# A change to a kernel

A Trainium2 kernel in Tile. Each change is traced through the code before it is run; then its result is given, and at the end why.

## The inputs

From the reference program:

~~~python
D_MODEL = 2048
BATCH = 1
SEQ = 256
DEPTH = 1
D_HEAD = 128
NSA_HEADS = 8
NSA_KV_GROUPS = 2
NSA_Q_PER_KV = NSA_HEADS // NSA_KV_GROUPS
SB_HEADS = 8
MIX_WIDTH = (NSA_HEADS + SB_HEADS) * D_HEAD
NSA_KV_WIDTH = NSA_KV_GROUPS * D_HEAD
IN_WIDTHS = (NSA_HEADS * D_HEAD,) + (NSA_KV_WIDTH,) * 6 + (NSA_HEADS * 3,) + (SB_HEADS * D_HEAD,) * 3
IN_COLS = sum(IN_WIDTHS)
CMP_LEN = 32
CMP_STRIDE = 16
SEL_LEN = 64
SEL_TOPK = 16
WINDOW = 512
Q_BLOCK = 128
T5_BUCKETS = 32
T5_MAX_DIST = 128
N_MEM = 256
MEM_HEADS = 4
MEM_HEAD_DIM = 128
PEER_N_KEYS = 128
PEER_N_EXPERTS = PEER_N_KEYS * PEER_N_KEYS
PEER_HEADS = 8
PEER_TOPK = 16
PEER_D_KEY = 256
PEER_TOK_BLOCK = 128
RMS_EPS = 1e-6
NEG_INF = -1e30
BIG = 1e9
kernel_name = 'hybrid_nsa_stickbreak_peer'
_drawn_inputs = setup_inputs
def setup_inputs(seed: int = 0) -> dict:
    key = jax.random.key(seed)
    ks = jax.random.split(key, 24)
    def nrm(k, shape, scale):
        return jax.random.normal(k, shape, jnp.float32) * scale
    def gain(k, shape):
        return 1.0 + 0.02 * jax.random.normal(k, shape, jnp.float32)
    L = DEPTH
    return {
        'x': nrm(ks[0], (BATCH, SEQ, D_MODEL), 1.0),
        'mem': nrm(ks[1], (BATCH, N_MEM, D_MODEL), 1.0),
        't5_table': nrm(ks[2], (T5_BUCKETS, NSA_HEADS), 0.2),
        'norm_mix': gain(ks[3], (L, D_MODEL)),
        'w_in': nrm(ks[4], (L, D_MODEL, IN_COLS), D_MODEL ** -0.5),
        'cmp_pos_k': nrm(ks[5], (L, CMP_LEN, D_HEAD), 0.02),
        'cmp_w1_k': nrm(ks[6], (L, CMP_LEN * D_HEAD, D_HEAD), (CMP_LEN * D_HEAD) ** -0.5),
        'cmp_w2_k': nrm(ks[7], (L, D_HEAD, D_HEAD), D_HEAD ** -0.5),
        'cmp_pos_v': nrm(ks[8], (L, CMP_LEN, D_HEAD), 0.02),
        'cmp_w1_v': nrm(ks[9], (L, CMP_LEN * D_HEAD, D_HEAD), (CMP_LEN * D_HEAD) ** -0.5),
        'cmp_w2_v': nrm(ks[10], (L, D_HEAD, D_HEAD), D_HEAD ** -0.5),
        'w_out': nrm(ks[11], (L, MIX_WIDTH, D_MODEL), MIX_WIDTH ** -0.5),
        'norm_mem_q': gain(ks[12], (L, D_MODEL)),
        'norm_mem_kv': gain(ks[13], (L, D_MODEL)),
        'w_mem_q': nrm(ks[14], (L, D_MODEL, MEM_HEADS * MEM_HEAD_DIM), D_MODEL ** -0.5),
        'w_mem_k': nrm(ks[15], (L, D_MODEL, MEM_HEADS * MEM_HEAD_DIM), D_MODEL ** -0.5),
        'w_mem_v': nrm(ks[16], (L, D_MODEL, MEM_HEADS * MEM_HEAD_DIM), D_MODEL ** -0.5),
        'w_mem_o': nrm(ks[17], (L, MEM_HEADS * MEM_HEAD_DIM, D_MODEL), (MEM_HEADS * MEM_HEAD_DIM) ** -0.5),
        'norm_ffn': gain(ks[18], (L, D_MODEL)),
        'peer_w_q': nrm(ks[19], (L, D_MODEL, PEER_HEADS * PEER_D_KEY), D_MODEL ** -0.5),
        'peer_sub_keys': nrm(ks[20], (L, PEER_HEADS, 2, PEER_N_KEYS, PEER_D_KEY // 2), (PEER_D_KEY // 2) ** -0.5),
        'peer_u': nrm(ks[21], (L, PEER_N_EXPERTS, D_MODEL), D_MODEL ** -0.5),
        'peer_v': nrm(ks[22], (L, PEER_N_EXPERTS, D_MODEL), (PEER_HEADS * PEER_TOPK) ** -0.5),
        'norm_final': gain(ks[23], (D_MODEL,)),
    }
def setup_inputs(seed=0):
    import zlib
    import numpy as np
    out = dict(_drawn_inputs(seed))
    spreads = {}
    factors = {'norm_mix': 5.058,
     'cmp_pos_k': 8.0,
     'cmp_pos_v': 8.0,
     'norm_mem_q': 8.0,
     'norm_mem_kv': 8.0,
     'norm_ffn': 54.727,
     'norm_final': 8.292}
    for name, (base, spread) in spreads.items():
        noise = np.random.default_rng([zlib.crc32(name.encode()), seed]).standard_normal(out[name].shape)
        drawn = base * np.exp(spread * noise) if base else spread * noise
        out[name] = __import__('jax').numpy.asarray(drawn.astype(out[name].dtype))
    for name, factor in factors.items():
        out[name] = (out[name] * factor).astype(out[name].dtype)
    return out
~~~

## The kernel

This version passes the check below. Parts that the changes do not touch are left out, as marked.

~~~python
import math
from contextlib import ExitStack
import numpy as np
import concourse.bass as bass
import concourse.tile as tile
from concourse import mybir
F32 = mybir.dt.float32
F32R = mybir.dt.float32r
U32 = mybir.dt.uint32
BF16 = mybir.dt.bfloat16
SYNC = mybir.DependencyInfo(mybir.DependencyClass.Sync, mybir.DependencyReason.DATA)
AF = mybir.ActivationFunctionType
ALU = mybir.AluOpType
AX = mybir.AxisListType
T = 256
D = 2048
KD = D // 128
# ... lines 18 to 22 left out
HALF = 1024
# ... lines 24 to 41 stand in the diff
        self.nc.sync.dma_start(t, src)
        return t
    def split(self, src, eng=None):
        return self.parts(self.raw(src), eng)
    def parts(self, raw, eng=None):
        nc = self.nc
        hi = self.st.tile([128, HALF], F32R, tag="hi", name="hi", bufs=HI)
        nc.scalar.activation(hi, raw, AF.Copy)
        lo = self.st.tile([128, HALF], F32R, tag="lo", name="lo", bufs=LO)
        self.last_lo = (eng or nc.vector).tensor_tensor(out=lo, in0=raw, in1=hi.bitcast(F32), op=ALU.subtract)
        return hi, lo
    def scaled(self, raw, val):
        nc = self.nc
        hi = self.st.tile([128, HALF], F32R, tag="hi", name="hi", bufs=HI)
        nc.scalar.activation(hi, raw, AF.Copy, scale=val)
        lo = self.st.tile([128, HALF], F32R, tag="lo", name="lo", bufs=LO)
        self.last_lo = nc.vector.scalar_tensor_tensor(lo, raw, val, hi.bitcast(F32), op0=ALU.mult, op1=ALU.subtract)
        return hi, lo
    def fm_mm(self, ps, hi, lo, pair, ks, first, last, m=128):
        mm = self.nc.tensor.matmul
        for n, k in enumerate(ks):
            mm(ps, hi[:, n * m:(n + 1) * m], pair[:, k, :], start=first and n == 0, stop=False)
        for n, k in enumerate(ks):
            mm(ps[:, T:], lo[:, n * m:(n + 1) * m], pair[:, k, :T], start=False,
               stop=last and n == len(ks) - 1)
    def fm_short(self, ps, hi, lo, pair, ks, off):
        mm = self.nc.tensor.matmul
# ... lines 69 to 75 left out
    def fm_block(self, tiles, pair, engs=(None, None)):
        ps = self.acc([128, 2 * T])
        for hf in range(2):
# ... lines 79 to 82 left out
        ps = self.acc([128, T])
# ... lines 84 to 88 left out
    def join(self, ps, out):
        nc = self.nc
        nc.scalar.activation(out, ps[:, T:], AF.Copy)
        nc.vector.tensor_add(out, out, ps[:, :T])
    def acc(self, shape):
        return self.accp.tile(shape, F32, tag="acc", name="acc", bufs=3)
    def tm_block(self, tiles, pair, hook=None):
        mm = self.nc.tensor.matmul
        ps = [self.acc([128, 512]) for _ in range(2)]
# ... lines 98 to 129 left out
        ps = self.ps.tile([128, T], F32, tag=tag, name="ps_ssq", bufs=bufs)
        nc.tensor.matmul(ps, self.ones, ssq, start=True, stop=True)
# ... lines 132 to 144 left out
    def run(self):
        nc, tc, a = self.nc, self.tc, self.a
        with ExitStack() as top:
# ... lines 148 to 151 left out
            self.dram = enter(tc.tile_pool(name="dram", bufs=1, space=bass.MemoryType.DRAM))
            self.st = enter(tc.tile_pool(name="st", bufs=1))
            self.pb = enter(tc.tile_pool(name="pb", bufs=1))
            c = self.cst
            self.ident = c.tile([128, 128], F32, name="ident")
# ... lines 157 to 162 left out
            nc.gpsimd.dma_start(self.ident, a["ident"])
            nc.gpsimd.dma_start(self.iota, a["iota"][:, :16])
            nc.vector.memset(self.ones, 1.0)
# ... lines 166 to 171 stand in the diff
            self.peer()
    def front(self):
        nc, tc, a = self.nc, self.tc, self.a
        with ExitStack() as es:
            fp = es.enter_context(tc.tile_pool(name="fp", bufs=1))
            ps = es.enter_context(tc.tile_pool(name="fps", bufs=1, space=bass.MemoryType.PSUM))
# ... lines 178 to 201 left out
            xp = self.pb.tile([128, KD, 2 * T], F32R, tag="pairb", name="pair_x")
# ... lines 203 to 249 left out
            v_sb = fp.tile([128, 2, 1024], F32, tag="v_sb", name="v_sb")
# ... lines 251 to 257 stand in the diff
            def clear(after):
                if todo:
                    dst, n = todo.pop(0)
                    ins = nc.gpsimd.dma_start(dst, zero[:, :n])
                    tc.add_manual_dep(ins.ins, after.ins.name, SYNC, reason="not before there is room")
# ... lines 263 to 271 left out
            for h in range(8):
                qk = []
                for n in range(2):
                    p = self.fm_block(a["w_sb"][h, n], xp)
                    t = fp.tile([128, T], F32, tag="qk%d" % n, name="qk", bufs=2)
                    self.join(p, t)
# ... lines 278 to 284 stand in the diff
                nc.gpsimd.dma_start(hT[:, q * 4:(q + 1) * 4, :], a["xT"][:, q * 4:(q + 1) * 4, :])
            ssq = fp.tile([128, T], F32, tag="ssq", name="ssq_h")
            hp = self.pb.tile([128, KD, 2 * T], F32R, tag="pairb", name="pair_h")
            for b in range(KD):
# ... lines 289 to 312 left out
            self.x3 = self.pb.tile([128, KD, 2 * T], F32R, tag="pairb", name="pair_f")
# ... lines 314 to 328 left out
        for tb in range(2):
# ... lines 330 to 344 left out
        row = fp.tile([8, 512], F32, tag="p", name="row", bufs=2)
# ... lines 346 to 349 left out
        for tb in range(2):
            src = bass.AP(tensor=dr.tensor, offset=dr.offset + 128 - tb * 128, ap=[[1, 128], [512, 8], [1, T]])
            nc.gpsimd.dma_start(rev[:, tb], src)
        turn = fp.tile([128, 128], F32, tag="tri", name="turn")
        nc.gpsimd.dma_start(turn, a["turn"])
        self.late = fp.tile([128, 1], F32, name="late")
# ... lines 356 to 408 left out
        src = fp.tile([128, KD * 24], F32, tag="l", name="wg", bufs=2)
        nc.sync.dma_start(src, a["w_gate"])
        hi = self.st.tile([128, HALF], F32R, tag="hi", name="wgh", bufs=HI)[:, :KD * 24]
        nc.scalar.activation(hi, src, AF.Copy)
        lo = self.st.tile([128, HALF], F32R, tag="lo", name="wgl", bufs=LO)[:, :KD * 24]
        nc.vector.tensor_tensor(out=lo, in0=src, in1=hi.bitcast(F32), op=ALU.subtract)
        p = self.acc([24, 2 * T])
        self.fm_mm(p, hi, lo, xp, range(KD), True, True, m=24)
# ... lines 417 to 421 left out
        for tb in range(2):
# ... lines 423 to 441 left out
        nc, fp, ps = self.nc, self.fp, self.ps
# ... lines 443 to 460 left out
                pt = ps.tile([128, 512], F32, tag="tp", name="ps_t", bufs=1)
# ... lines 462 to 483 left out
        pt = ps.tile([16, 512], F32, tag="tp", name="ps_tc", bufs=1)
# ... lines 485 to 493 left out
        hi = op[:, hs, tq]
# ... lines 495 to 498 left out
        nc, fp, ps = self.nc, self.fp, self.ps
# ... lines 500 to 507 left out
        nc.scalar.activation(u, u, AF.Exp, scale=-1.0)
# ... lines 509 to 522 left out
        nc, fp, ps = self.nc, self.fp, self.ps
        pl = ps.tile([128, 2, T], F32, tag="lg", name="ps_ml", bufs=2)
        for tb in range(2):
            nc.tensor.matmul(pl[:, tb, :], qm[:, tb * 128:(tb + 1) * 128], kmT[:, h, :], start=True, stop=True)
        m = fp.tile([128, 2], F32, tag="mm", name="mm", bufs=2)
# ... lines 528 to 531 left out
        for tb in range(2):
# ... lines 533 to 535 left out
        for tb in range(2):
            nc.vector.tensor_scalar_mul(e[:, tb, :], e[:, tb, :], z[:, tb:tb + 1])
        pt = ps.tile([128, 512], F32, tag="tp", name="ps_mt", bufs=1)
# ... lines 539 to 549 left out
    def peer(self):
        nc, tc, a = self.nc, self.tc, self.a
        with ExitStack() as es:
            self.ba = ba = es.enter_context(tc.tile_pool(name="ba", bufs=1, reuse_waits="tile"))
            self.gw = es.enter_context(tc.tile_pool(name="gw", bufs=1, reuse_waits="tile"))
# ... lines 555 to 566 left out
            with ExitStack() as e2:
                ps = self.ps = e2.enter_context(tc.tile_pool(name="ups", bufs=2, reuse_waits="tile", space=bass.MemoryType.PSUM))
                pieces = []
                with tc.tile_pool(name="tk", bufs=1, reuse_waits="tile") as tk:
# ... lines 571 to 578 left out
                    whole = tk.tile([128, KD, T], F32, name="whole")
# ... lines 580 to 585 left out
                    for h in range(8):
# ... lines 587 to 592 left out
                        for p2 in range(2):
# ... lines 594 to 598 left out
                            else:
                                p = self.fm_block(a["w_pq"][2 * h + p2], self.x3)
                                self.join(p, q)
                            pq.append(q)
                            if pieces and (2 * h + p2) % 4 != 3:
                                pieces.pop(0)()
# ... lines 605 to 613 stand in the diff
                    assert c <= 8 * GROUP, c
                self.bb = bb = es.enter_context(tc.tile_pool(name="bb", bufs=1, reuse_waits="tile"))
                for b in range(8):
                    self.hidden_tile(bb)
                cl = self.cl = es.enter_context(tc.tile_pool(name="cl", bufs=1, reuse_waits="tile"))
                self.before = cl.tile([128, 128], BF16, name="before")
                src = self.gw.tile([128, T], F32, tag="a", name="before_f", bufs=2)[:, :128]
                nc.gpsimd.dma_start(src, a["before"])
                nc.vector.tensor_copy(self.before, src)
# ... lines 623 to 640 stand in the diff
                        self.table_read(t, g)
                        done.setdefault(c + 1, []).append((g, t))
                    self.u_chunk(c, c >= first)
                    for g, t in done.pop(c, []):
                        d = self.buf[g // GROUP][:, g % GROUP:g % GROUP + 4, :T]
# ... lines 646 to 666 stand in the diff
        nc = self.nc
        for q in range(4):
            xs = slice(q * 4, q * 4 + 4)
# ... lines 670 to 674 left out
        t = pool.tile([128, GROUP, W], F32, tag="hb", name="hb", bufs=8)
# ... lines 676 to 678 left out
    def table_read(self, dst, i):
        n = dst.shape[1]
        ins = self.nc.gpsimd.dma_start(dst, self.by_key[:, i * T:(i + n) * T].rearrange("j (i t) -> j i t", t=T))
        for old in self.spread.values():
            for w in old:
                self.tc.add_manual_dep(ins.ins, w.ins.name, SYNC, reason="gates of the table")
    def u_chunk(self, i, gated):
        nc, a = self.nc, self.a
        dst = self.buf[i // GROUP][:, i % GROUP, :T]
        p = self.fm_block(a["U"][i], self.x3)
        t = self.gw.tile([128, T], F32, tag="a", name="ut", bufs=2) if gated else dst
        self.join(p, t)
# ... lines 691 to 714 stand in the diff
            x = self.gw.tile([128, T], F32, tag="a", name="pairs", bufs=2)[:, :n].unsqueeze(1)
# ... lines 716 to 724 stand in the diff
                nc.tensor.matmul(p[:n, j, :], src[:, j, :], self.ones_b, start=True, stop=True)
            got["tot"] = tot = cl.tile([128, 4, 128], BF16, tag="tot", name="tot")
            nc.vector.tensor_copy(tot[:n, :k], p[:n, :k])
        def ranks(src, k):
            tot = got["tot"]
            p = got["p"] = pool.tile([128, 4, 128], F32, tag=tag, name="ps_rank", bufs=bufs)
            for j in range(k):
                nc.tensor.matmul(p[:, j, :n], self.before, src[:, j, :], start=True, stop=False)
# ... lines 733 to 763 stand in the diff
            self.written[part].append(ins)
            return ins
        return steps, [(lambda i=i: write(i)) for i in range(lo, hi)]
    def topk_pieces(self, h, tb, pq, sk):
        nc, tk = self.nc, self.tk
        st = {}
# ... lines 770 to 778 left out
            p = self.ps.tile([128, 2, 128], F32, tag="sc", name="ps_s")
# ... lines 780 to 854 left out
    def put_gate(self, h, tb, s):
        tc = self.tc
        ins = self.nc.gpsimd.indirect_dma_start(
            out=self.table, out_offset=bass.IndirectOffsetOnAxis(ap=self.place[tb][:, s:s + 1], axis=0),
            in_=self.total[tb][:, s:s + 1], in_offset=None, bounds_check=128 * 128 * T - 1, oob_is_err=False)
        tc.declare_no_dep(ins.ins, group="gates", reason="places of their own, or ordered by hand")
        tc.add_to_no_dep_group("gates", ins.ins)
        for w in self.spread.get((h - 1, tb), []):
            tc.add_manual_dep(ins.ins, w.ins.name, SYNC, reason="the same place")
# ... lines 864 to 871 stand in the diff
                      ((1, ALL, b[ALL] - 1, b[ALL]),),
# ... lines 873 to 876 left out
            wide, thin = (sorted(x) for x in kinds)
# ... lines 878 to 884 left out
    def after(self, ins, part):
        assert len(self.written[part]) == PARTS[part][1] - PARTS[part][0]
        for w in self.written[part]:
            self.tc.add_manual_dep(ins.ins, w.ins.name, SYNC, reason="rows of the lists")
    def listed(self, part, cls):
        n, r = CAPS[part][cls], BASE[part][cls]
        return self.rows[part][r:r + n * 128, :].rearrange("(k p) w -> p k w", p=128)
    def fetch(self, i):
        nc = self.nc
        part, cls, k = self.seq[i]
        if (part, cls) not in self.index:
            t = self.cl.tile([128, CAPS[part][cls]], U32, name="index%d%d" % (part, cls))
            ins = nc.gpsimd.dma_start(t.unsqueeze(2), self.listed(part, cls)[:, :, T:T + 1].bitcast(U32))
            self.after(ins, part)
            self.index[part, cls] = t
        raw = self.homes[i].tile([128, GROUP * W], F32, tag="hb", name="vrows", bufs=8)[:, :D]
        nc.gpsimd.indirect_dma_start(
            out=raw, out_offset=None, in_=self.a["V"],
            in_offset=bass.IndirectOffsetOnAxis(ap=self.index[part, cls][:, k:k + 1], axis=0),
            bounds_check=16383, oob_is_err=False)
        self.sets[i] = raw
    def v_phase(self):
        nc, tc, a = self.nc, self.tc, self.a
        fin = self.pb.tile([128, 4, D], F32, tag="pairb", name="fin")
        res = fin[:, 0:2, :].rearrange("p a d -> p (a d)").rearrange("p (k t) -> p k t", k=KD)
        gain = fin[:, 2, :]
        vw = self.gw
        mm = nc.tensor.matmul
        with ExitStack() as es:
# ... lines 914 to 920 stand in the diff
            def products(tb, hf, passes, last=False):
                first = not started[tb][hf]
                for n, (h, v) in enumerate(passes):
                    for q in range(2):
                        mm(out[tb][hf * 2 + q], h, v[:, q * 512:(q + 1) * 512], start=first and n == 0,
                           stop=last and n == len(passes) - 1)
                started[tb][hf] = True
            def hidden_pair(src):
                n = src.shape[-1]
                hh = vw.tile([128, T], F32R, tag="a", name="hh", bufs=2)[:, :n]
                nc.scalar.activation(hh, src, AF.Copy)
                hl = vw.tile([128, T], F32R, tag="b", name="hl", bufs=2)[:, :n]
                nc.vector.tensor_tensor(out=hl, in0=src, in1=hh.bitcast(F32), op=ALU.subtract)
                return hh, hl
            def begin(first, n):
                t = self.st.tile([128, 4 * W], F32, tag="raw", name="listed", bufs=RAW)
# ... lines 937 to 969 left out
            def run(upto, beside=[], steps=[]):
                while at[0] < self.ends[upto]:
# ... lines 972 to 979 left out
                    for hf in range(2):
                        for unit in units:
# ... lines 982 to 987 left out
                            elif beside:
                                ins = beside.pop(0)()
                                tc.add_manual_dep(ins.ins, self.last_lo.ins.name, SYNC, reason="beside a block")
# ... lines 991 to 994 left out
# ... lines 995 to 1007 stand in the diff
                run(0, late, steps)
                assert not steps
            bank(1)
            run(1, late)
            for tb in range(2):
                for k in range(KD):
# ... lines 1014 to 1020 stand in the diff
            run(3)
            run(4)
            sq = self.st.tile([128, HALF], F32, tag="hi", name="sq", bufs=HI)[:, :512]
# ... lines 1024 to 1055 left out
            for q in (3, 0, 1, 2):
                cs = slice(q * 512, (q + 1) * 512)
                if q == 3:
                    nc.scalar.activation(og[:, cs], out[1][q], AF.Copy, scale=y)
                    nc.gpsimd.tensor_mul(og[:, cs], og[:, cs], gain[:, cs])
# ... lines 1061 to 1074 stand in the diff
                                        op0=ALU.is_ge, op1=ALU.mult)
# ... lines 1076 to 1105 stand in the diff
        w.reshape(k // 1024, 8, 128, c // 128, 128).transpose(3, 0, 2, 1, 4).reshape(c // 128, k // 1024, 128, 1024))
def _tm(w):
    k, c = w.shape
# ... lines 1109 to 1116 left out
def arrays_of(x, mem, t5_table, norm_mix, w_in, cmp_pos_k, cmp_w1_k, cmp_w2_k, cmp_pos_v, cmp_w1_v,
# ... lines 1118 to 1122 left out
    q, kc, vc, ks, vs, kw, vw, gate, qs, kb, vb = np.split(
        w, np.cumsum([1024, 256, 256, 256, 256, 256, 256, 24, 1024, 1024]), axis=1)
# ... lines 1125 to 1142 left out
    r["w_mem_k"] = _fm(np.asarray(w_mem_k[0]))
    r["w_mem_v"] = _tm(np.asarray(w_mem_v[0]))
    r["w_mem_o"] = c(np.asarray(w_mem_o[0]).reshape(4, 128, 8, 2, 128).transpose(2, 1, 3, 0, 4).reshape(8, 128, 1024))
# ... lines 1146 to 1151 stand in the diff
    r["iota"] = np.tile(np.arange(128, dtype=f), (128, 1))
# ... lines 1153 to 1178 left out
~~~

## The check

Each version is built for the chip and then run in the instruction-level simulator with its race detector on. The run must end, and the outputs must be finite and agree with the reference within bounds. A version can fail by a data race, a semaphore race, a deadlock, NaN or inf, wrong values, a read of memory that it has not written, or a refusal by the build. The simulator fills memory that was never written with NaN and refuses most reads of bytes that still belong to an earlier tile. Tile gives a tile its slot at its first write; tiles of one tag take their slots in the order in which the code first writes them, while other ready work may be reordered; a deadlock over slots is found when the kernel is built.

## Change 1, to the kernel above

~~~diff
--- before.py
+++ after.py
@@ -24,18 +24,22 @@
 RAW, HI, LO = 4, 3, 3
 GROUP = 8
 W = 258
-PARTS = ((0, 84), (84, 128))
+C1 = 84
+PARTS = ((0, 76), (76, 123), (C1, 128))
 ONE0, ONE1, FEW0, FEW1, ALL = range(5)
-CAPS = ((16, 16, 5, 5, 15), (8, 8, 3, 3, 9))
+CAPS = ((14, 14, 5, 5, 14), (10, 10, 4, 4, 10), (12, 4, 5, 18))
+UONE, UFEW0, UFEW1, UALL = range(4)
+UTILES = sum(CAPS[2])
+assert PARTS[1][1] == C1 + UTILES
 BASE, ROWS = [], []
 for caps in CAPS:
-    BASE.append([sum(caps[:j]) * 128 for j in range(5)])
+    BASE.append([sum(caps[:j]) * 128 for j in range(len(caps))])
     ROWS.append(sum(caps) * 128)
 BIG = 1 << 20
 class Layer:
     def __init__(self, tc, a):
         self.tc, self.nc, self.a = tc, tc.nc, a
-        self.written = ([], [])
+        self.written = ([], [], [])
         self.spread = {}
     def raw(self, src):
         t = self.st.tile([128, 4 * W], F32, tag="raw", name="raw", bufs=RAW)[:, :HALF]
@@ -166,6 +170,8 @@
             self.hres = self.dram.tile([128, KD, T], F32, name="hres")
             self.rows = [self.dram.tile([n + (hi - lo) * 128, W], F32, name="rows%d" % part)
                          for part, (n, (lo, hi)) in enumerate(zip(ROWS, PARTS))]
+            self.xrows = self.dram.tile([T, D], F32, name="xrows")
+            self.xcols = self.dram.tile([128, KD * T], F32, name="xcols")
             self.table = self.dram.tile([128 * 128 * T, 1], F32, name="table")
             self.by_key = self.table.rearrange("(j x) o -> j (x o)", j=128)
             self.front()
@@ -251,7 +257,7 @@
             zero = fp.tile([128, 8 * T], F32, tag="qT", name="zero")
             nc.vector.memset(zero, 0.0)
             todo = [(self.by_key[:, q * 2048:(q + 1) * 2048], 2048) for q in range(16)]
-            for part in range(2):
+            for part in range(3):
                 for r in range(0, ROWS[part], 7 * 128):
                     n = min(7, (ROWS[part] - r) // 128)
                     todo.append((self.rows[part][r:r + n * 128, :].rearrange("(p n) w -> p (n w)", n=n), n * W))
@@ -278,7 +284,7 @@
                     nc.gpsimd.tensor_mul(t, t, rstd)
                     qk.append(t)
                 after = self.stick(h, qk[0], qk[1], v_sb, sbm, tri, op)
-                for _ in range(2):
+                for _ in range(3):
                     clear(after)
             hT = fp.tile([128, KD, T], F32, tag="big", name="hT")
             for q in range(4):
@@ -605,9 +611,12 @@
                             some(4)
                         for tb in range(2):
                             pieces += self.topk_pieces(h, tb, pq, sk)
+                    nc.sync.dma_start(self.xcols, whole.rearrange("p k t -> p (k t)"))
                     c = 0
                     while pieces:
                         self.u_chunk(c, False)
+                        if 4 <= c < 12 and c % 2:
+                            self.turn_tokens(whole, (c - 4) // 2)
                         c += 1
                         pieces.pop(0)()
                         some(4)
@@ -623,18 +632,31 @@
                 self.ones_b = cl.tile([128, 128], BF16, name="ones_b")
                 nc.vector.memset(self.ones_b, 1.0)
                 self.count = cl.tile([128, 2, 128], F32, name="count")
-                self.over = cl.tile([128, 2], F32, name="over")
+                self.rcount = self.count[:, :, C1:]
+                self.over = cl.tile([128, 3], F32, name="over")
                 self.plan()
                 end = c + (len(puts) + 3) // 4
-                first = (end + 20 + GROUP - 1) // GROUP * GROUP
+                first = 72
+                assert end + 9 < first - 5
                 early = list(range(0, first, 4))
                 done = {}
-                part = 0
-                late, steps = [], []
-                while c < 128:
-                    if c % GROUP == 3 and c + 5 >= first and c + 5 < 128:
-                        self.table_read(self.buf[(c + 5) // GROUP][:, :, :T], c + 5)
-                    if c >= end + 9 and early:
+                marks, writes = [], []
+                while c < C1:
+                    if c % GROUP == 3 and first <= c + 5 < C1:
+                        n = min(GROUP, C1 - c - 5)
+                        self.table_read(self.buf[(c + 5) // GROUP][:, :n, :T], c + 5)
+                    if c == end + 9:
+                        for i in range(C1, 128, GROUP):
+                            i -= i % GROUP
+                            n = max(C1 - i, 0)
+                            self.table_read(self.buf[i // GROUP][:, n:, :T], i + n)
+                        for i in range(C1, 128, 2):
+                            marks.append(lambda i=i: self.signs(self.buf[i // GROUP][:, i % GROUP:i % GROUP + 2, :T],
+                                                                self.rcount[:, :, i - C1:i - C1 + 2]))
+                        steps, writes = self.lists(2, ps, "sc", 2)
+                        for p in range(0, len(steps), 2):
+                            marks.append(lambda p=p: [f() for f in steps[p:p + 2]])
+                    if c >= end + 12 and early:
                         g = early.pop(0)
                         t = self.st.tile([128, 4 * W], F32, tag="raw", name="gates", bufs=RAW)
                         t = t[:, :4 * T].rearrange("p (i t) -> p i t", t=T)
@@ -646,21 +668,31 @@
                         nc.vector.tensor_mul(d, d, t)
                         self.counts(g, g + 4)
                     some(4)
-                    if c >= first and (c % 4 == 3 or c >= 124):
-                        self.counts(c if c >= 124 else c - 3, c + 1)
+                    if c >= first and c % 4 == 3:
+                        self.counts(c - 3, c + 1)
+                    if c > end + 9:
+                        if len(marks) > 4:
+                            for _ in range(min(6, len(marks) - 4)):
+                                marks.pop(0)()
+                        elif marks:
+                            marks.pop(0)()
+                        else:
+                            for _ in range(4):
+                                if writes:
+                                    writes.pop(0)()
                     c += 1
-                    if part == 0 and c >= PARTS[0][1] and not early and not done:
-                        steps, late = self.lists(0, ps, "sc", 2)
-                        part = 1
-                    if part == 1 and not late and len(self.sets) < 10 and c % 3:
-                        self.fetch(len(self.sets))
+                assert not (early or done or marks or writes or puts), (early, done, marks, writes, puts)
+                steps, writes = self.lists(0, ps, "sc", 2)
+                def beside():
                     if steps:
                         steps.pop(0)()
-                    else:
-                        for _ in range(4):
-                            if late:
-                                late.pop(0)()
-                assert part == 1 and len(self.sets) == 10 and not late and not puts, (c, late, self.sets)
+                    elif writes:
+                        writes.pop(0)()
+                    elif len(self.sets) < 9:
+                        self.fetch(len(self.sets))
+                self.listed_products(beside)
+                while steps or writes or len(self.sets) < 9:
+                    beside()
             self.accs.close()
             self.v_phase()
     def renew(self, whole):
@@ -691,24 +723,156 @@
         nc.scalar.activation(t, t, AF.Gelu_apprx_tanh)
         if gated:
             nc.vector.tensor_mul(dst, dst, t)
+    def signs(self, src, dst):
+        n = src.shape[1]
+        t = self.gw.tile([128, 2, T], BF16, tag="b", name="signs", bufs=2)[:, :n, :]
+        self.nc.scalar.activation(t, src, AF.Sign)
+        self.nc.vector.tensor_reduce(out=dst, in_=t.rearrange("p i (b t) -> p b i t", b=2),
+                                     axis=AX.X, op=ALU.add, apply_absolute_value=True)
+    def slots(self, i, n):
+        b, i = (self.buf, i) if i < C1 else (self.lbuf, i - C1)
+        return b[i // GROUP][:, i % GROUP:i % GROUP + n, :]
     def counts(self, lo, hi):
-        b, lo0 = lo // GROUP, lo // GROUP * GROUP
         for i in range(lo, hi, 2):
             n = min(2, hi - i)
-            t = self.gw.tile([128, 2, T], BF16, tag="b", name="signs", bufs=2)[:, :n, :]
-            self.nc.scalar.activation(t, self.buf[b][:, i - lo0:i - lo0 + n, :T], AF.Sign)
-            self.nc.vector.tensor_reduce(out=self.count[:, :, i:i + n],
-                                         in_=t.rearrange("p i (b t) -> p b i t", b=2),
-                                         axis=AX.X, op=ALU.add, apply_absolute_value=True)
+            self.signs(self.slots(i, n)[:, :, :T], self.count[:, :, i:i + n])
+    def turn_tokens(self, whole, n):
+        nc = self.nc
+        tb, k0 = n // 2, n % 2 * 8
+        t = self.st.tile([128, 4 * W], F32, tag="raw", name="turned", bufs=RAW)[:, :HALF]
+        for q in range(2):
+            p = self.ps.tile([128, 512], F32, tag="tp", name="ps_turn", bufs=3)
+            for j in range(4):
+                nc.tensor.transpose(p[:, j * 128:(j + 1) * 128],
+                                    whole[:, k0 + q * 4 + j, tb * 128:(tb + 1) * 128], self.ident)
+            nc.scalar.activation(t[:, q * 512:(q + 1) * 512], p, AF.Copy)
+        nc.sync.dma_start(self.xrows[tb * 128:(tb + 1) * 128, n % 2 * HALF:(n % 2 + 1) * HALF], t)
+    def listed_products(self, beside):
+        nc, ps, mm = self.nc, self.ps, self.nc.tensor.matmul
+        v = nc.vector
+        caps = CAPS[2]
+        wide = sorted(((k + 0.5) / caps[c], c, k) for c in (UFEW0, UFEW1, UALL) for k in range(caps[c]))
+        seq = []
+        for j, x in enumerate(wide):
+            seq.append(x[1:])
+            for k in range(j * caps[UONE] // len(wide), (j + 1) * caps[UONE] // len(wide)):
+                seq.append((UONE, k))
+        self.lbuf = []
+        state = {}
+        def start(n):
+            cls, k = seq[n]
+            if n % GROUP == 0:
+                self.lbuf.append(self.bb.tile([128, GROUP, W], F32, tag="hb", name="lb", bufs=8))
+            row = self.lbuf[n // GROUP][:, n % GROUP, :]
+            ins = nc.sync.dma_start(row, self.listed(2, cls)[:, k, :])
+            self.after(ins, 2)
+            pool = self.bb if n < 14 else self.ba
+            u = pool.tile([128, GROUP * W], F32, tag="hb", name="urows", bufs=8)[:, :D]
+            nc.gpsimd.indirect_dma_start(
+                out=u, out_offset=None, in_=self.a["Un"],
+                in_offset=bass.IndirectOffsetOnAxis(ap=row[:, T:T + 1].bitcast(U32), axis=0),
+                bounds_check=16383, oob_is_err=False)
+            st = state[n] = {"row": row, "u": u, "cls": cls}
+            if cls == UONE:
+                best = self.gw.tile([128, 8], F32, tag="best", name="best", bufs=2)
+                at = self.gw.tile([128, 8], U32, tag="at", name="at", bufs=2)
+                v.max(out=best, in_=row[:, :T])
+                v.max_index(out=at, in_max=best, in_values=row[:, :T])
+                x = pool.tile([128, GROUP * W], F32, tag="hb", name="xr", bufs=8)[:, :D]
+                nc.gpsimd.indirect_dma_start(
+                    out=x, out_offset=None, in_=self.xrows,
+                    in_offset=bass.IndirectOffsetOnAxis(ap=at[:, 0:1], axis=0),
+                    bounds_check=T - 1, oob_is_err=False)
+                st["x"] = x
+        def single(n):
+            st = state[n]
+            a = self.gw.tile([128, 1], F32, tag="dot", name="dot", bufs=2)
+            v.tensor_tensor_reduce(out=st["u"], in0=st["u"], in1=st["x"], scale=1.0, scalar=0.0,
+                                   op0=ALU.mult, op1=ALU.add, accum_out=a)
+            nc.scalar.activation(a, a, AF.Gelu_apprx_tanh)
+            v.tensor_scalar_mul(st["row"][:, :T], st["row"][:, :T], a)
+        def turn(n, q):
+            st = state[n]
+            if q % 2 == 0:
+                hi = self.st.tile([128, HALF], F32R, tag="hi", name="hi", bufs=HI)
+                lo = self.st.tile([128, HALF], F32R, tag="lo", name="lo", bufs=LO)
+                st.setdefault("w", []).append((hi, lo))
+            cs = slice(q % 2 * 512, q % 2 * 512 + 512)
+            hi, lo = (x[:, cs] for x in st["w"][q // 2])
+            p = ps.tile([128, 512], F32, tag="tp", name="ps_tp", bufs=3)
+            for j in range(4):
+                k = 4 * q + j
+                nc.tensor.transpose(p[:, j * 128:(j + 1) * 128], st["u"][:, k * 128:(k + 1) * 128], self.ident)
+            nc.scalar.activation(hi, p, AF.Copy)
+            v.tensor_tensor(out=lo, in0=p, in1=hi.bitcast(F32), op=ALU.subtract)
+            st["q", q] = hi, lo
+        def times(n, q):
+            st = state[n]
+            hi, lo = st["q", q]
+            if q == 0:
+                st["acc"] = self.acc([128, 2 * T])
+            p, ks = st["acc"], range(4 * q, 4 * q + 4)
+            if st["cls"] == UALL:
+                self.fm_mm(p, hi, lo, self.x3, ks, q == 0, q == 3)
+                return
+            tb = st["cls"] - UFEW0
+            for j, k in enumerate(ks):
+                x = self.x3[:, k, :].rearrange("p (h t) -> p h t", h=2)[:, :, tb * 128:(tb + 1) * 128]
+                mm(p[:, :T].rearrange("p (h t) -> p h t", h=2), hi[:, j * 128:(j + 1) * 128], x,
+                   start=q == 0 and j == 0, stop=False)
+            for j, k in enumerate(ks):
+                mm(p[:, 128:T], lo[:, j * 128:(j + 1) * 128], self.x3[:, k, tb * 128:(tb + 1) * 128], start=False,
+                   stop=q == 3 and j == 3)
+        def close(n):
+            st = state[n]
+            p = st["acc"]
+            t = self.gw.tile([128, T], F32, tag="a", name="ut", bufs=2)
+            dst = st["row"][:, :T]
+            if st["cls"] == UALL:
+                self.join(p, t)
+            else:
+                tb = st["cls"] - UFEW0
+                t, dst = t[:, :128], dst[:, tb * 128:(tb + 1) * 128]
+                nc.scalar.activation(t, p[:, 128:T], AF.Copy)
+                v.tensor_add(t, t, p[:, :128])
+            nc.scalar.activation(t, t, AF.Gelu_apprx_tanh)
+            v.tensor_mul(dst, dst, t)
+        heavy = [n for n in range(len(seq)) if seq[n][0] != UONE]
+        ahead, counted = 3, 0
+        for n in range(ahead):
+            start(n)
+        for q in range(4):
+            turn(0, q)
+        for n in range(len(seq)):
+            if n + ahead < len(seq):
+                start(n + ahead)
+            if seq[n][0] == UONE:
+                single(n)
+            else:
+                j = heavy.index(n)
+                for q in range(4):
+                    if j + 1 < len(heavy):
+                        turn(heavy[j + 1], q)
+                    times(n, q)
+                    beside()
+                close(n)
+            if n >= counted + 3:
+                self.counts(C1 + counted, C1 + counted + 2)
+                counted += 2
+        while counted < len(seq):
+            m = min(2, len(seq) - counted)
+            self.counts(C1 + counted, C1 + counted + m)
+            counted += m
     def lists(self, part, pool, tag, bufs):
         nc, tc, cl = self.nc, self.tc, self.cl
         lo, hi = PARTS[part]
         n = hi - lo
         v = nc.vector
         cap, base = CAPS[part], BASE[part]
+        sides = len(cap) - 1
         t = lambda tag, k, dt=F32: cl.tile([128, k, n], dt, tag=tag, name=tag)
-        c = self.count[:, :, lo:hi]
-        both, f, ok = t("both", 1, BF16), t("f", 4, BF16), t("ok", 4)
+        c = self.rcount if part == 2 else self.count[:, :, lo:hi]
+        both, f, ok = t("both", 1, BF16), t("f", sides, BF16), t("ok", sides)
         where = cl.tile([128, n], U32, tag="where", name="where")
         got = {}
         def flags():
@@ -716,9 +880,13 @@
             v.tensor_mul(x[:, 0], c[:, 0], c[:, 1])
             for j in range(2):
                 v.scalar_tensor_tensor(ok[:, j], x[:, 0], 0.0, c[:, j], op0=ALU.is_equal, op1=ALU.mult)
-            v.tensor_scalar(f[:, 0:2], ok[:, 0:2], 1.0, None, op0=ALU.is_equal)
-            v.tensor_scalar(f[:, 2:4], ok[:, 0:2], 2.0, None, op0=ALU.is_ge)
             v.tensor_scalar(both[:, 0], x[:, 0], 0.0, None, op0=ALU.is_gt)
+            v.tensor_scalar(f[:, sides - 2:], ok[:, 0:2], 2.0, None, op0=ALU.is_ge)
+            if part < 2:
+                v.tensor_scalar(f[:, 0:2], ok[:, 0:2], 1.0, None, op0=ALU.is_equal)
+            else:
+                v.tensor_add(x[:, 0], ok[:, 0], ok[:, 1])
+                v.tensor_scalar(f[:, 0:1], x, 1.0, None, op0=ALU.is_equal)
         def totals(src, k):
             p = pool.tile([128, 4, 128], F32, tag=tag, name="ps_tot", bufs=bufs)
             for j in range(k):
@@ -733,31 +901,31 @@
                 nc.tensor.matmul(p[:, j, :n], tot[:n, j, :], self.before[:n, :n], start=False, stop=True)
         def place():
             p = got["p"]
-            for j in range(4):
+            for j in range(sides):
                 v.scalar_tensor_tensor(ok[:, j], p[:, j, :n], float(cap[j] * 128), f[:, j], op0=ALU.is_lt, op1=ALU.mult)
             v.tensor_sub(f, f, ok)
-            for j in range(4):
+            for j in range(sides):
                 v.scalar_tensor_tensor(ok[:, j], p[:, j, :n], float(base[j] - BIG), ok[:, j], op0=ALU.add, op1=ALU.mult)
-            for j in range(4):
+            for j in range(sides):
                 v.tensor_add(both[:, 0], both[:, 0], f[:, j])
         def spots():
             p = got["p"]
-            limit = float(cap[ALL] * 128)
+            limit = float(cap[-1] * 128)
             x = self.gw.tile([128, T], F32, tag="a", name="spots", bufs=2)[:, :n].unsqueeze(1)
-            v.tensor_scalar(x[:, 0], p[:, 0, :n], limit, ROWS[part] - limit - base[ALL], op0=ALU.is_ge, op1=ALU.mult)
-            v.scalar_tensor_tensor(x[:, 0], p[:, 0, :n], float(base[ALL] - BIG), x[:, 0], op0=ALU.add, op1=ALU.add)
+            v.tensor_scalar(x[:, 0], p[:, 0, :n], limit, ROWS[part] - limit - base[-1], op0=ALU.is_ge, op1=ALU.mult)
+            v.scalar_tensor_tensor(x[:, 0], p[:, 0, :n], float(base[-1] - BIG), x[:, 0], op0=ALU.add, op1=ALU.add)
             v.tensor_mul(x[:, 0], x[:, 0], both[:, 0])
-            for j in range(4):
+            for j in range(sides):
                 v.tensor_add(x[:, 0], x[:, 0], ok[:, j])
             v.tensor_scalar(x[:, 0], x[:, 0], float(BIG), None, op0=ALU.add)
             v.tensor_copy(where, x[:, 0])
             v.tensor_reduce(out=self.over[:, part:part + 1], in_=both[:, 0], axis=AX.X, op=ALU.add)
-        steps = [flags, lambda: totals(f, 4), lambda: ranks(f, 4), place, lambda: totals(both, 1),
+        steps = [flags, lambda: totals(f, sides), lambda: ranks(f, sides), place, lambda: totals(both, 1),
                  lambda: ranks(both, 1), spots]
         def write(i):
             ins = nc.gpsimd.indirect_dma_start(
                 out=self.rows[part], out_offset=bass.IndirectOffsetOnAxis(ap=where[:, i - lo:i - lo + 1], axis=0),
-                in_=self.buf[i // GROUP][:, i % GROUP, :], in_offset=None,
+                in_=self.buf[i // GROUP][:, i % GROUP, :] if part == 2 else self.slots(i, 1)[:, 0, :], in_offset=None,
                 bounds_check=ROWS[part] + n * 128 - 1, oob_is_err=False)
             tc.declare_no_dep(ins.ins, group="rows%d" % part, reason="rows of their own")
             tc.add_to_no_dep_group("rows%d" % part, ins.ins)
@@ -864,8 +1032,8 @@
         self.spread.setdefault((h, tb), []).append(ins)
     def plan(self):
         self.seq, self.bundles, self.ends, self.sets, self.index = [], [], [], {}, {}
-        self.homes = ([self.ba] * 8 + [self.bb] * 2) * 4 + ([self.ba] * 8 + [self.bb] * 8) * 4
-        a, b = CAPS
+        self.homes = ([self.ba] * 8 + [self.bb] * 1) * 4 + ([self.ba] * 8 + [self.bb] * 8) * 4
+        a, b = CAPS[:2]
         for lists in (((0, ONE0, 0, 5), (0, FEW0, 0, a[FEW0])),
                       ((0, ONE0, 5, a[ONE0]), (0, ONE1, 0, a[ONE1]), (0, FEW1, 0, a[FEW1]), (0, ALL, 0, a[ALL])),
                       ((1, ONE0, 0, b[ONE0]), (1, ONE1, 0, b[ONE1] - 3), (1, FEW0, 0, b[FEW0]), (1, ALL, 0, b[ALL] - 1)),
@@ -914,7 +1082,7 @@
             psum = lambda n: tc.tile_pool(name=n, bufs=1, reuse_waits="tile", space=bass.MemoryType.PSUM)
             out = []
             started = [[False, False], [False, False]]
-            left = [[sum(c[ONE0 + tb] + c[FEW0 + tb] + c[ALL] for c in CAPS)] * 2 for tb in range(2)]
+            left = [[sum(c[ONE0 + tb] + c[FEW0 + tb] + c[ALL] for c in CAPS[:2])] * 2 for tb in range(2)]
             def bank(tb):
                 ps = es.enter_context(psum("vps%d" % tb))
                 out.append([ps.tile([128, 512], F32, name="out%d%d" % (tb, q)) for q in range(4)])
@@ -995,13 +1163,13 @@
             with psum("cps") as cps:
                 steps, late = self.lists(1, cps, "sc", 2)
                 def excess():
-                    tot = cps.tile([128, 2], F32, name="ps_over")
+                    tot = cps.tile([128, 3], F32, name="ps_over")
                     nc.tensor.matmul(tot, self.ones, self.over, start=True, stop=True)
-                    for part in range(2):
+                    for part in range(3):
                         nc.vector.tensor_scalar(self.over[:, part:part + 1], tot[:, part:part + 1],
-                                                -128.0 * CAPS[part][ALL], 0.0, op0=ALU.add, op1=ALU.max)
+                                                -128.0 * CAPS[part][-1], 0.0, op0=ALU.add, op1=ALU.max)
                     flag = self.cl.tile([128, 1], F32, name="flag")
-                    nc.vector.tensor_add(flag, self.over[:, 0:1], self.over[:, 1:2])
+                    nc.vector.tensor_reduce(out=flag, in_=self.over, axis=AX.X, op=ALU.add)
                     self.flag = self.cl.tile([128, 1], mybir.dt.int32, name="flag_i")
                     nc.vector.tensor_copy(self.flag, flag)
                 steps.append(excess)
@@ -1014,7 +1182,7 @@
                     mm(out[tb][k // 4][:, k % 4 * 128:(k % 4 + 1) * 128], res[:, k, tb * 128:(tb + 1) * 128],
                        self.ident, start=False, stop=False)
             run(2)
-            self.rest(hidden_pair, products)
+            self.rest(hidden_pair, products, out, fin[:, 3, :])
             one = vw.tile([128, 1], F32, tag="fy", name="one", bufs=2)
             nc.scalar.activation(one, gain[:, :1], AF.Square)
             nc.scalar.activation(one, one, AF.Sqrt)
@@ -1061,14 +1229,18 @@
                 else:
                     nc.vector.scalar_tensor_tensor(og[:, cs], out[1][q], y, gain[:, cs], op0=ALU.mult, op1=ALU.mult)
                 store(1, q)
-    def rest(self, hidden_pair, products):
+    def rest(self, hidden_pair, products, out, kept):
         nc, tc, a, cl = self.nc, self.tc, self.a, self.cl
-        V2 = a["V"].rearrange("e (n d) -> (e n) d", n=2)
-        count = nc.values_load(self.flag[0:1, 0:1], min_val=0, max_val=16384)
+        mm = nc.tensor.matmul
+        V2, U2 = (a[n].rearrange("e (n d) -> (e n) d", n=2) for n in ("V", "Un"))
+        R = 128 - C1
+        count = nc.values_load(self.flag[0:1, 0:1], min_val=0, max_val=3 * 16384)
         with tc.If(count > 0):
             order = self.st.tile([128, HALF], F32R, tag="lo", name="order", bufs=LO).bitcast(F32)[:, :128]
             nc.sync.dma_start(order, a["order"])
-            for part, (lo, hi) in enumerate(PARTS):
+            done = self.dram.tile([R * 128, W], F32, name="rest_done")
+            def places(part):
+                lo, hi = PARTS[part]
                 n = hi - lo
                 x = cl.tile([128, n], F32, tag="ok", name="rest_x")
                 nc.vector.tensor_scalar(x, order[:, :n], self.over[:, part:part + 1], float(BIG),
@@ -1076,30 +1248,70 @@
                 nc.vector.scalar_tensor_tensor(x, order[:, :n], float(ROWS[part]), x, op0=ALU.add, op1=ALU.add)
                 at = cl.tile([128, n], U32, tag="where", name="rest_at")
                 nc.vector.tensor_copy(at, x)
-                for j in range(n):
-                    t = self.st.tile([128, 4 * W], F32, tag="raw", name="rest_h", bufs=RAW)
-                    nc.vector.memset(t[:, :W], 0.0)
-                    ins = nc.gpsimd.indirect_dma_start(
-                        out=t[:, :W], out_offset=None, in_=self.rows[part],
-                        in_offset=bass.IndirectOffsetOnAxis(ap=at[:, j:j + 1], axis=0),
-                        bounds_check=ROWS[part] + n * 128 - 1, oob_is_err=False)
-                    h = hidden_pair(t[:, :T])
-                    idf = self.gw.tile([128, 1], F32, tag="idf", name="idf", bufs=2)
-                    nc.vector.tensor_copy(idf, t[:, T:T + 1].bitcast(U32))
-                    for hf in range(2):
-                        e2 = self.gw.tile([128, 1], F32, tag="e2", name="e2", bufs=2)
-                        nc.vector.tensor_scalar(e2, idf, 2.0, float(hf), op0=ALU.mult, op1=ALU.add)
-                        e2i = self.gw.tile([128, 1], U32, tag="e2i", name="e2i", bufs=2)
-                        nc.vector.tensor_copy(e2i, e2)
-                        raw = self.st.tile([128, 4 * W], F32, tag="raw", name="rest_v", bufs=RAW)[:, :HALF]
-                        nc.gpsimd.indirect_dma_start(
-                            out=raw, out_offset=None, in_=V2,
-                            in_offset=bass.IndirectOffsetOnAxis(ap=e2i, axis=0),
-                            bounds_check=32767, oob_is_err=False)
-                        vh, vl = self.parts(raw)
-                        for tb in range(2):
-                            hh, hl = (y[:, tb * 128:(tb + 1) * 128] for y in h)
-                            products(tb, hf, ((hh, vh), (hl, vh), (hh, vl)))
+                return at
+            def row(part, at, j):
+                t = self.st.tile([128, 4 * W], F32, tag="raw", name="rest_h", bufs=RAW)
+                nc.vector.memset(t[:, :W], 0.0)
+                nc.gpsimd.indirect_dma_start(
+                    out=t[:, :W], out_offset=None, in_=self.rows[part],
+                    in_offset=bass.IndirectOffsetOnAxis(ap=at[:, j:j + 1], axis=0),
+                    bounds_check=ROWS[part] + at.shape[1] * 128 - 1, oob_is_err=False)
+                return t
+            def halves(t, src):
+                idf = self.gw.tile([128, 1], F32, tag="idf", name="idf", bufs=2)
+                nc.vector.tensor_copy(idf, t[:, T:T + 1].bitcast(U32))
+                for hf in range(2):
+                    e2 = self.gw.tile([128, 1], F32, tag="e2", name="e2", bufs=2)
+                    nc.vector.tensor_scalar(e2, idf, 2.0, float(hf), op0=ALU.mult, op1=ALU.add)
+                    e2i = self.gw.tile([128, 1], U32, tag="e2i", name="e2i", bufs=2)
+                    nc.vector.tensor_copy(e2i, e2)
+                    raw = self.st.tile([128, 4 * W], F32, tag="raw", name="rest_v", bufs=RAW)[:, :HALF]
+                    nc.gpsimd.indirect_dma_start(
+                        out=raw, out_offset=None, in_=src,
+                        in_offset=bass.IndirectOffsetOnAxis(ap=e2i, axis=0),
+                        bounds_check=32767, oob_is_err=False)
+                    yield hf, raw
+            def values(t):
+                h = hidden_pair(t[:, :T])
+                for hf, raw in halves(t, V2):
+                    vh, vl = self.parts(raw)
+                    for tb in range(2):
+                        hh, hl = (y[:, tb * 128:(tb + 1) * 128] for y in h)
+                        products(tb, hf, ((hh, vh), (hl, vh), (hh, vl)))
+            for q in range(2):
+                nc.vector.tensor_copy(kept[:, q * 512:(q + 1) * 512], out[1][2 + q])
+            xs = []
+            for q in range(2):
+                x = self.bb.tile([128, GROUP * W], F32, tag="hb", name="rest_x", bufs=8)[:, :D]
+                nc.sync.dma_start(x, self.xcols[:, q * D:(q + 1) * D])
+                xs.append(x)
+            at = places(2)
+            for j in range(R):
+                t = row(2, at, j)
+                for hf, raw in halves(t, U2):
+                    w = self.st.tile([128, HALF], F32R, tag="hi", name="rest_w", bufs=HI).bitcast(F32)
+                    for q in range(2):
+                        for k in range(4):
+                            cs = slice(q * 512 + k * 128, q * 512 + (k + 1) * 128)
+                            nc.tensor.transpose(out[1][2][:, k * 128:(k + 1) * 128], raw[:, cs], self.ident)
+                        nc.vector.tensor_copy(w[:, q * 512:(q + 1) * 512], out[1][2])
+                    for k in range(8):
+                        mm(out[1][3][:, :T], w[:, k * 128:(k + 1) * 128], xs[hf][:, k * T:(k + 1) * T],
+                           start=hf == 0 and k == 0, stop=hf == 1 and k == 7)
+                h = self.gw.tile([128, T], F32, tag="a", name="rest_u", bufs=2)
+                nc.scalar.activation(h, out[1][3][:, :T], AF.Gelu_apprx_tanh)
+                nc.vector.tensor_mul(t[:, :T], t[:, :T], h)
+                nc.sync.dma_start(done[j * 128:(j + 1) * 128, :], t[:, :W])
+            for q in range(2):
+                mm(out[1][2 + q], self.ident, kept[:, q * 512:(q + 1) * 512], start=True, stop=False)
+            for part in range(2):
+                at = places(part)
+                for j in range(at.shape[1]):
+                    values(row(part, at, j))
+            for j in range(R):
+                t = self.st.tile([128, 4 * W], F32, tag="raw", name="rest_h", bufs=RAW)
+                nc.sync.dma_start(t[:, :W], done[j * 128:(j + 1) * 128, :])
+                values(t)
 def _fm(w):
     k, c = w.shape
     return np.ascontiguousarray(
@@ -1146,6 +1358,7 @@
     r["w_pq"] = _fm(np.asarray(peer_w_q[0]))
     r["subkeys"] = c(np.asarray(peer_sub_keys[0]).reshape(16, 128, 128).transpose(2, 0, 1))
     r["U"] = c(np.asarray(peer_u[0]).reshape(128, 128, 2, 8, 128).transpose(0, 2, 4, 3, 1).reshape(128, 2, 128, 1024))
+    r["Un"] = c(np.asarray(peer_u[0]))
     r["V"] = c(np.asarray(peer_v[0]))
     r["ident"] = np.eye(128, dtype=f)
     r["turn"] = np.eye(128, dtype=f)[::-1].copy()
~~~

### Trace

1. Hunks in order.
 - Constants: `PARTS` becomes 0..76, 76..123 and 84..128; `CAPS[2] = (12, 4, 5, 18)`, so `UTILES` = 39; a third `written` list.
 - DRAM `xrows` and `xcols`, more zero fills, three `clear` calls per head.
 - peer: `xcols` store, `turn_tokens`, `over` with 3 columns, a chunk loop ending at 84, then `listed_products(beside)`.
 - New `signs`, `slots`, `turn_tokens`, `listed_products`: tag `hb` of `bb` and `ba`, tags `hi`, `lo`, `a`, PSUM `tp` and `acc`.
 - `lists` with `sides`; `homes` with 8 `ba` then 1 `bb`; `left`, `excess` and `rest` reworked; input `Un`.

2. Constants. 12+4+5+18 = 39 and 84+39 = 123, so `assert PARTS[1][1] == C1 + UTILES` holds. `BASE[2]` has four entries, and `cap[-1]` is 18. For part 2, `sides` = 3: `f[:, 1:]` takes the two FEW flags and `f[:, 0:1]` takes the ONE flag. Each column is written once. Closed.

3. Who writes part 2's bytes? `table_read` fills the gates of i = 84..127 at `c == end + 9`. The rows go out by `in_=self.buf[i // GROUP][:, i % GROUP, :]`, with the id column from `hidden_tile`. `self.after(ins, 2)` orders each listed read behind all 44 writes, and `assert not (... writes ...)` shows these were emitted before. Closed.

4. `xrows`: n = 0..3 gives tb 0,0,1,1 and column halves 0,1,0,1, so all 256 by 2048 are written. c = 5, 7, 9, 11 gives (c-4)//2 = 0, 1, 2, 3. The loop must reach c = 11; `pieces` is built in omitted lines. The gather of `x` reads the DRAM tile later, tracked by the tile dependencies. No fault is shown.

5. Operands of `turn`: the subtract has one PSUM input, `p`, and one SBUF input, `hi`. The Trainium skill (PSUM) allows VectorE one tensor input from PSUM, and 4-byte outputs. One transpose group fills 512 fp32 columns, one bank. `times` writes [128, 512] fp32, also one bank, with `start` only at the first matmul. For FEW, the first product covers columns 0..255 and the low product adds to 128..255. Legal.

6. `hb` slots in `bb`. The eight hold buf[8..15]. buf[11..15] (i = 88..127) are last used by part 2's writes, so five are free; buf[8] waits for part 0's writes, buf[9] and buf[10] for part 1's.
 Sequence: UONE follows heavy 2, 4, 6, 8, 11, 13, 15, 17, 20, 22, 24, 26. So n = 0, 1, 2 are heavy, 3 one, 4, 5 heavy, 6 one, 7, 8 heavy, 9 one.
 - Before `start(3)`: lb0, u1, u2 are live, u0 having been read by `turn(0, 0..3)`. Adding u3 and x3 gives 5.
 - `start(6)` at n = 3: lb0, u3, x3, u5, u6, x6 is 6. Does it lock? `single(3)` reads u3, x3 and its row in lb0, needs nothing of x6, and can be scheduled first; it frees two.
 - `start(9)` at n = 6: lb0, lb1, u6, x6, u8, u9, x9 is 7, and `single(6)` brings it to 5.
 - `start(13)` at n = 10: 6, and the `turn` of n = 11 frees u11.
 From n = 14 the u tiles are in `ba`. Closed for `bb`.

7. `hb` slots in `ba` at the change-over. `start(14)` is emitted at n = 11, after 8 heavy items and 32 `beside` calls: 7 steps and 25 writes. buf[0..2] are then released (24 rows). The writes depend on finished counts only, so more slots follow. Middle trip fine.

8. `ba` at the end. What else takes this tag? `fetch`: `raw = self.homes[i].tile([128, GROUP * W], ... tag="hb", name="vrows", bufs=8)`, with `homes = ([self.ba] * 8 + [self.bb] * 1)`. Fetches 0..7 take eight `ba` slots, all there are. The result is kept in `self.sets[i]` and consumed in `v_phase`.
 When are they emitted? Part 0 has 7 steps and 76 writes, so `beside` calls 1..83 use them up, and call 84 is `fetch(0)`. Heavy item j makes calls 4j+1..4j+4. So call 84 falls in j = 20, calls 85..88 in j = 21, and 89..92 in j = 22: `fetch(8)` is call 92. There are 27 heavy items, so 108 calls, and all nine fetches come inside the loop.

9. Which u tiles remain? Heavy 20, 21, 22 are n = 28, 30, 31. At n = 31, `start(34)` has been emitted. Afterwards n = 32..35 emit `start(35)` to `start(38)`, each with `pool = self.bb if n < 14 else self.ba`, so `ba`; n = 35 and 38 are UONE and take an x tile as well. First writes within the tag go in code order, so u35 comes after vrows 0..7. When u35 is to be written, eight `ba` slots belong to vrows 0..7.

10. Could a vrows tile be released first? Its readers are the passes of `run` in `v_phase`, which split it through `hi` and `lo` tiles. The remaining `turn` calls (heavy 24 is n = 34, heavy 25 n = 36, heavy 26 n = 37) take `hi` and `lo` tiles of the same `st` tags earlier in code order. `turn(36, ...)` reads u36, which comes behind u35. So the v_phase splits wait on u36, u36 waits for a `ba` slot, and that slot waits on the v_phase splits. The output banks close a second loop: `self.accs.close()` and the `vps` pools come after `listed_products`, whose last `acc` tiles need u36 and u37.

11. Could reordering help, as in step 6? There the release was by independent work. Here every releasing reader depends on later tiles. Even if the fetched rows are delayed, tag order puts all eight ahead of u35. The ninth, in `bb`, finds buf[8] released and is harmless.

12. `rest`, briefly: `kept` saves out[1][2] and out[1][3] before they serve as scratch; the identity matmul with `start=True` restores them before `values`. `hf == 0 and k == 0` starts the group and `hf == 1 and k == 7` ends it; the transposes use the other bank.

13. Forecast: the cycle on `ba`'s `hb` slots is fixed by counts (8 slots, 8 fetched rows held, u35..u38 still to come) and holds on every schedule. It should be reported while the kernel is built, before any value is computed.

Verdict before the run: it deadlocks (chance of passing: 5 in 100).

### Result

The version deadlocked.

~~~text
DeadlockException: Deadlock detected!
Tile fin_14676 (needed by I-14685, InstDMACopy from kernel.py::1162) is waiting for a slot of tag 'pairb' of pool 'pb' (bufs=1); all of that tag's slots are held by pair_f_4585.
Tile listed_14990 (needed by I-14991, InstDMACopy from kernel.py::1109) is waiting for a slot of tag 'raw' of pool 'st' (bufs=4); all of that tag's slots are held by listed_14709, listed_14779, listed_14855, listed_14916.
Tile vrows_14912 (needed by I-14915, InstDMACopy from kernel.py::1069) is waiting for a slot of tag 'hb' of pool 'bb' (bufs=8); all of that tag's slots are held by hb_9179, hb_9181, lb_12058, lb_12515, lb_13006, lb_13583, lb_14155, vrows_14351.
Tile urows_14364 (needed by I-14367, InstDMACopy from kernel.py::771) is waiting for a slot of tag 'hb' of pool 'ba' (bufs=8); all of that tag's slots are held by vrows_14146, vrows_14201, vrows_14220, vrows_14241, vrows_14260, vrows_14292, vrows_14311, vrows_14332.
If the tiles on a line above must be live at the same time, raise bufs= for their tag or give some of them another tag.
  line 1388, in kernel: with tile.TileContext(nc, schedule_with_timeline_sim=True) as tc:
~~~

## Trying a fix

Step 8, carried on by steps 9 and 10, found this. The last line has urows_14364 in pool ba behind eight vrows, the fetches 0..7 that beside emits before listed_products ends. Only v_phase frees them. The repair has to emit them after the last urows and xr.

~~~diff
--- before.py
+++ after.py
@@ -689,9 +689,9 @@
                     elif writes:
                         writes.pop(0)()
-                    elif len(self.sets) < 9:
-                        self.fetch(len(self.sets))
                 self.listed_products(beside)
-                while steps or writes or len(self.sets) < 9:
+                while steps or writes:
                     beside()
+                while len(self.sets) < 9:
+                    self.fetch(len(self.sets))
             self.accs.close()
             self.v_phase()
~~~

Every urows and xr tile now precedes vrows 0..7 in tag order, and its readers need none of them, so ba drains. In bb the holders are buf[9], buf[10] and five lb tiles; the ninth row takes the slot of buf[8], which part 0's writes free. The count of fetched rows stays at 9. What remains is a fault the build error hid: a capacity, a race or a value in the listed products or in rest. Chance of passing: 72 in 100.

The patched version passed the check.

The run confirms that emitting the fetches after `listed_products` clears the slot cycle, and that no second fault showed in the check; the patched version was not run on a chip. It cures the fault. What it gives up is the emission of fetched V rows beside the last listed products. The words "has to emit them after" were too strong: the bound on `len(self.sets)` in `beside` could instead be set low enough to leave `ba` slots for the remaining requests. The closing `while` would then have to call `fetch` itself for the rest, because `beside` would stop short of 9 and the loop would never end.

## Why change 1 failed

The rule comes from the stated check: tiles of one tag are first written in code order, so reordering cannot put a later `urows` tile ahead of fetched rows that were emitted before it.

Before the change, fetches were emitted in the chunk loop as well, but that loop requested no further `hb` tile from `ba`. Rows held there until `v_phase` stood only in front of later fetched rows, and `v_phase` did not need those before its own passes could release the first ones.

On a chip. The build stops while the instructions are being ordered, so no program exists and nothing reaches a chip.

The trace in hindsight. The forecast of the trace was right. Steps 8 and 9 decided it, and they hold.

Step 7 is false in "The writes depend on finished counts only": each write also reads `where`, made by the seven steps, and `spots` takes a slot of tag `a` that `close` shares.

Step 10 names `hi`, `lo` and output banks, partly from left-out lines of `run`. The message instead prints `fin` waiting for `pairb`, held by `pair_f`, which is `self.x3` and is still read by the unfinished `times` calls. The trace did not name that wait. Steps 3 and 4 lean on left-out `hidden_tile` and `pieces`.

The patched version's build and run bear out steps 5 and 6. For the values in step 12 they say less, since whether the run entered the `tc.If` of `rest` is not printed.

To carry over. When prefetches for a later phase are emitted inside a loop that still requests tiles of the same tag and pool, count the slots they hold at each remaining request, since Tile's code order within a tag lets no later tile pass them.
